# A change to a kernel

A Trainium2 kernel in raw Bass. Each change is traced through the code before it is run; then its result is given, and at the end why.

## The inputs

From the reference program:

~~~python
D_MODEL = 1024
BATCH = 1
SEQ = 256
DEPTH = 1
GRID_W = 64
CTX_LEN = 256
HEAD_DIM = 64
ATTN_HEADS = 8
ATTN_KV_HEADS = 2
GQA_GROUP = ATTN_HEADS // ATTN_KV_HEADS
RET_HEADS = 8
ATTN_WIDTH = ATTN_HEADS * HEAD_DIM
KV_WIDTH = ATTN_KV_HEADS * HEAD_DIM
RET_WIDTH = RET_HEADS * HEAD_DIM
MIX_WIDTH = ATTN_WIDTH + RET_WIDTH
IN_PROJ_WIDTH = ATTN_WIDTH + 2 * KV_WIDTH + 4 * RET_WIDTH
SPLITS = (ATTN_WIDTH, ATTN_WIDTH + KV_WIDTH, ATTN_WIDTH + 2 * KV_WIDTH,
          ATTN_WIDTH + 2 * KV_WIDTH + RET_WIDTH, ATTN_WIDTH + 2 * KV_WIDTH + 2 * RET_WIDTH,
          ATTN_WIDTH + 2 * KV_WIDTH + 3 * RET_WIDTH)
FFN_HIDDEN = -(-8 * D_MODEL // (3 * 256)) * 256
N_MOD = 6
QBLOCK = 128
RET_CHUNK = 128
ROPE_BASE = 10000.0
ATTN_SCALE = HEAD_DIM ** -0.5
EPS = 1e-6
D_MIX = D_MODEL
HGRN_W = D_MIX // 2
CONV_W = D_MIX - HGRN_W
HGRN_HEADS = 4
HGRN_DV = HGRN_W // HGRN_HEADS
HGRN_DK = 128
HGRN_F = HGRN_HEADS * HGRN_DK
CONV_GROUPS = 8
CONV_K = 3
CHUNK = 64
def setup_inputs(seed=0):
    out = dict(first_inputs(seed))
    for name, value in second_inputs(seed + 1).items():
        if name != "x":
            out[name + "_2"] = value
    return out
def setup_inputs(seed=0):
    import zlib
    import numpy as np
    out = dict(_drawn_inputs(seed))
    spreads = {}
    factors = {'g_post_mix': 2.733,
     'g_post_ffn': 2.841,
     'q_norm_g': 8.0,
     'k_norm_g': 8.0,
     'ffn1_norm_2': 5.902,
     'mix_norm_2': 2.919,
     'lb_param_2': 8.0,
     'hgrn_out_norm_2': 8.0,
     'xattn_norm_2': 8.0,
     'mem_norm_2': 8.0,
     'ffn2_norm_2': 24.046,
     'final_norm_2': 8.085}
    for name, (base, spread) in spreads.items():
        noise = np.random.default_rng([zlib.crc32(name.encode()), seed]).standard_normal(out[name].shape)
        drawn = base * np.exp(spread * noise) if base else spread * noise
        out[name] = __import__('jax').numpy.asarray(drawn.astype(out[name].dtype))
    for name, factor in factors.items():
        out[name] = (out[name] * factor).astype(out[name].dtype)
    return out
~~~

## The kernel

This version passes the check below. Parts that the changes do not touch are left out, as marked.

~~~python
from contextlib import ExitStack
import numpy as np
import concourse.bass as bass
from concourse import mybir
F32 = mybir.dt.float32
F32R = mybir.dt.float32r
I32 = mybir.dt.int32
ALU = mybir.AluOpType
ACT = mybir.ActivationFunctionType
AX = mybir.AxisListType
P = 128
T = 256
TB = T // P
D = 1024
KC = D // P
HD = 64
HEADS = 8
# ... lines 18 to 20 left out
FFN = 2816
UP = FFN // 256
HG_HEADS = 4
MEM_HEADS = 4
MEM_HD = D // MEM_HEADS
EPS = 1e-6
UNIT = 2048
# ... lines 28 to 45 stand in the diff
N_MOD = 24
# ... lines 47 to 54 stand in the diff
    for _ in range(MODS_BEHIND.get(_v, 0)):
# ... lines 56 to 61 left out
def mods_behind(v):
    u = RAW_AT[("w", v)] + 1
    mods = []
    while STREAM[u][0] == "mod":
# ... lines 66 to 78 stand in the diff
_at = 0
# ... lines 80 to 92 left out
def shape_constants():
    i = np.arange(P, dtype=np.float32)
    ident = np.eye(P, dtype=np.float32)
# ... lines 96 to 101 left out
    rows = lambda a: np.broadcast_to(a, (P, a.shape[-1]))
    ctx_dist = np.stack([T - 1 - i, T - 1 - (i + P), i, i + P], axis=1)
    inv = (10000.0 ** (-np.arange(HD // 4, dtype=np.float32) / (HD // 4))).astype(np.float32)
    row, col = np.floor(t / 64), t % 64
# ... lines 106 to 127 left out
    def streamed(self, name, bank):
        self.of[name] = (bank, self.fills[bank], None)
        self.fills[bank] += 1
    def signalled(self, name, bank):
        self.of[name] = (bank, self.fills[bank], self.signals[bank])
        self.fills[bank] += 1
        self.signals[bank] += 1
FIRST_T = [(stage, 2 * half + e) for half in range(2) for stage in ("xT", "ctxT") for e in range(2)]
def plan_banks():
    plan = BankPlan()
# ... lines 138 to 146 left out
        for tb in range(TB):
# ... lines 148 to 153 left out
        for tb in range(TB):
# ... lines 155 to 170 left out
    for tb in range(TB):
# ... lines 172 to 175 left out
    for tb in range(TB):
        plan.streamed(("qr", tb), 1 + tb)
    plan.signalled(("kaT", 0), 0)
    for tb in range(TB):
        plan.streamed(("gr", tb), 5 + tb)
    for q in range(2):
        plan.signalled(("qaT", q), 3 + q)
    for q in range(2):
# ... lines 184 to 193 stand in the diff
    plan.streamed(("ret", 1), 2)
    for r in range(HEADS):
        plan.signalled(("ret_scores", r), 1 + 2 * (r % 2))
    for c in range(2):
        for tb in range(TB):
# ... lines 199 to 206 left out
    values(1, [5, 7])
# ... lines 208 to 213 stand in the diff
            plan.streamed((part, tb), bank)
# ... lines 215 to 226 left out
    for blk in range(TB):
        plan.signalled(("decay", LEVELS, blk), [4, 7][blk])
# ... lines 229 to 234 stand in the diff
        for tb in range(TB):
            plan.streamed(("mix2_out", tb, c), tb * 2 + c)
    four_transposes("xattT")
    for c in range(2):
# ... lines 239 to 244 stand in the diff
        plan.signalled(("mprobsT", h), 5 + h % 2)
    for half in range(2):
        for tb in range(TB):
# ... lines 248 to 250 left out
        for tb in range(TB):
# ... lines 252 to 255 left out
def two_blocks_kernel(nc, io):
    plan = plan_banks()
# ... lines 258 to 260 left out
    def sem(name):
        if name not in named:
            named[name] = sems.enter_context(nc.semaphore(name))
        return named[name]
    with sems, stack:
        def sb(name, shape, dt=F32):
            return stack.enter_context(nc.sbuf_tensor(name, shape, dt))
        raw = sb("raw", [P, RING, UNIT])
        w_hi = sb("w_hi", [P, RING, UNIT], F32R)
        w_lo = sb("w_lo", [P, RING, UNIT], F32R)
# ... lines 271 to 276 left out
        memT_hi = over.enter_context(nc.sbuf_tensor("memT_hi", [P, KC, T], F32R))
        over.close()
        rows = sb("rows", [P, TB, D])
        memT_lo = sb("memT_lo", [P, KC, T], F32R)
        memKT = sb("memKT", [P, KC, T])
        memV = sb("memV", [P, TB, D])
# ... lines 283 to 292 left out
        mod_row = sb("mod_row", [P, 512])
# ... lines 294 to 298 left out
        ident = fixed[:, 0:P]
        ones = fixed[:, P:2 * P]
        def col(name, a=0, b=None):
            lo, hi = COLS[name]
            return cols[:, lo + a:(lo + b if b is not None else hi)]
# ... lines 304 to 338 left out
        krn = carve(at, TB, 512); y_mix = carve(at, TB, D); at += 1024
        qrn = carve(at, TB, 512); at += 1024
# ... lines 341 to 346 stand in the diff
        silu_gr = carve(at, TB, 512); tables = carve(at, 4, TB * HD); at += 1024
# ... lines 348 to 357 left out
        row_inv = sb("row_inv", [P, 16])
# ... lines 359 to 371 left out
        silu_zg = carve(at, TB, 512); at += 1024
# ... lines 373 to 379 stand in the diff
        qk_dec = [xn[:, b, :] for b in range(2)]
        mq = carve(0, TB, D)
        mqT = carve(2048, KC, T)
        mprobs = carve(4096, 2, T)
        mprobsT = carve(4608, 2, 4 * P)
        bank = [stack.enter_context(nc.psum_tensor(f"bank{b}", [P, 512], F32)) for b in range(8)]
        bank_full = [sem(f"bank{b}_full") for b in range(8)]
        bank_read = [sem(f"bank{b}_read") for b in range(8)]
        raw_ready = [sem(f"raw_ready{s}") for s in range(RING)]
        mod_used = sem("mod_used")
        hi_ready = sem("hi_ready")
        split_ready = sem("split_ready")
        split_used = sem("split_used")
        def free(eng, name):
            b, k, _ = plan.of[name]
            if k:
                eng.wait_ge(bank_read[b], k)
            return bank[b]
        def filled(eng, name):
            b, _, s = plan.of[name]
            eng.wait_ge(bank_full[b], s + 1)
            return bank[b]
        def read_out(eng, name):
            b, k, _ = plan.of[name]
            eng.wait_ge(bank_read[b], k + 1)
        def bank_of(name):
            return bank[plan.of[name][0]]
# ... lines 407 to 410 left out
        def raw_free(sp, u):
            kind, n = STREAM[u - RING]
            if kind == "w":
                sp.wait_ge(split_ready, n + 1)
# ... lines 415 to 418 left out
        def over_heads(ap, n, d):
            return ap.unsqueeze(1).to_broadcast([P, n, d])
        def product_done(eng, name, c):
# ... lines 422 to 428 stand in the diff
        def x_added(name, tb):
            return lambda eng: [read_out(eng, (*name, tb, c)) for c in range(2)]
# ... lines 431 to 433 left out
        def _(sp):
# ... lines 435 to 437 left out
            sp.dma_start(cols[:], io["cols"]).then_inc(sem("cols_loaded"), 16)
            sp.dma_start(fixed[:], io["fixed"]).then_inc(sem("fixed_loaded"), 16)
            for u in range(HEAD_UNITS):
                if u >= RING:
                    raw_free(sp, u)
                sp.dma_start(raw[:, u % RING, :], io["weights"][u]).then_inc(raw_ready[u % RING], 16)
# ... lines 444 to 446 left out
            for u in range(HEAD_UNITS, HEAD_UNITS + RING):
                raw_free(sp, u)
                sp.dma_start(raw[:, u % RING, :], io["weights"][u]).then_inc(raw_ready[u % RING], 16)
            assert first % RING == 0
            with sp.Fori(0, first // RING - 1) as i:
                for j in range(RING):
                    u0 = HEAD_UNITS + RING + j
                    sp.wait_ge(split_ready, i * RING + (W_REG + j + 1))
                    sp.dma_start(raw[:, u0 % RING, :], io["weights"][bass.ds(i * RING + u0, 1)].rearrange("a p n -> (a p) n"))\
                        .then_inc(raw_ready[u0 % RING], 16)
            for tb in range(TB):
                sp.wait_ge(sem("out_ready"), tb + 1)
                sp.dma_start(io["out"][tb], xn[:, tb, :]).then_inc(sem("stored"), 16)
            sp.wait_ge(sem("stored"), 16 * TB)
        @block.scalar
        def _(act):
            def high_part(v_slot, u_slot, loads, used, waits=True):
# ... lines 464 to 468 left out
            def split_to(n):
                while split[0] < min(n, N_W):
                    v = split[0]
                    u = RAW_AT[("w", v)]
                    high_part(v % RING, u % RING, 16 * (u // RING + 1), v - RING + 1, v >= RING)
                    split[0] += 1
            def used(v):
                act.wait_ge(split_used, v + 1)
# ... lines 477 to 482 left out
            def norm_stats(src, ready):
                ready(act)
                n = norms[0]
                norms[0] += 1
                if n:
                    act.wait_ge(sem("norm_rstd"), n)
                act.activation(squares_out[0], src[:, 0, :], ACT.Square, accum_out=ssq[:, 0:1]).then_inc(sem("norm_ss_a"), 1)
                act.wait_ge(sem("norm_ss_a"), n + 1)
                act.wait_ge(sem("norm_ss_v"), n + 1)
                act.activation(rms[:, :], ssq[:, :], ACT.Sqrt, scale=1.0 / D, bias=eps[:, 0:1]).then_inc(sem("norm_rms"), 1)
                act.wait_ge(sem("norm_rstd"), n + 1)
            squares_out = [memV[:, 0, :]]
            def norm_scale(src, dst):
                act.activation(dst[:, 0, :], src[:, 0, :], ACT.Copy, scale=rstd[:, 0:1]).then_inc(sem("xn_a"), 1)
            def split_T(stage, gain=None, shifted=False, hi=hT_hi, n=4, qs=None, first=0):
                for q in qs or range(n):
# ... lines 499 to 507 left out
                    else:
                        act.activation(hi[:, 2 * q, :], b[:, 0:T], ACT.Copy, scale=gain[:, 2 * q:2 * q + 1])
                        act.activation(hi[:, 2 * q + 1, :], b[:, T:2 * T], ACT.Copy, scale=gain[:, 2 * q + 1:2 * q + 2])\
                            .then_inc(sem("T_hi"), 1)
# ... lines 512 to 517 stand in the diff
                    filled(act, ("modT", g - 1))
# ... lines 519 to 521 left out
            act.activation(silu_c[:, :, 0:2], col("cond").rearrange("p (k c) -> p k c", c=2), ACT.Silu).then_inc(sem("silu_c"), 1)
            act.activation(lg_rows[:, :], col("decay_rows"), ACT.Exp).then_inc(sem("lg_exp"), 1)
            act.activation(lg_pairs[:, :], col("decay_pairs"), ACT.Exp).then_inc(sem("lg_exp"), 1)
            norm_stats(x, lambda e: e.wait_ge(sem("x_loaded"), 16))
            norm_scale(x, xn)
            norm_stats(ctx_in, lambda e: e.wait_ge(sem("ctx_loaded"), 16))
# ... lines 528 to 536 left out
            for fb in range(2):
                for jb in range(TB):
                    a = act.activation(ctx_decay[:, 2 * fb + jb, :], lg_rows[:, 8 * fb:8 * fb + 8], ACT.Exp,
                                       scale=c1("ctx_dist", 2 * fb + jb, 2 * fb + jb + 1))
                    a.then_inc(sem("ctx_decay"), 1)
            norm_stats(mem_in, lambda e: e.wait_ge(sem("mem_loaded"), 16))
# ... lines 543 to 588 left out
            ins.then_inc(read_sem(("kaT", 0)), 1)
# ... lines 590 to 596 stand in the diff
            for tb in range(TB):
# ... lines 598 to 606 stand in the diff
                if r >= 2:
                    read_out(act, ("ret_scores", r - 2))
                act.activation(decay_mats[r % 2], decay_arg, ACT.Exp).then_inc(sem("decay_mat"), 1)
            def query_decays(r):
                if r:
                    act.wait_ge(sem("q_decayed"), r)
# ... lines 613 to 639 stand in the diff
                    decays(0)
# ... lines 641 to 643 left out
            act.wait_ge(sem("att_step"), 2 * HEADS)
# ... lines 645 to 647 left out
            for r in range(2, HEADS):
# ... lines 649 to 660 stand in the diff
            for tb in range(TB):
                act.wait_ge(sem("ret_centred"), tb + 1)
                act.activation(probs[:, tb, :], xn[:, tb, 512:1024], ACT.Square).then_inc(sem("ret_sq"), 1)
# ... lines 664 to 691 left out
            def ffn(f):
                up, dn = W_UP[f], W_DN[f]
                def silu_gate(c, before):
                    act.wait_ge(split_used, before)
                    for tb in range(TB):
                        act.activation(gate[:, c % 3, tb, :], bank[(c % 3) * 2 + tb][:, 0:256], ACT.Silu,
                                       scale=rstd[:, tb:tb + 1] if f else 1.0)\
# ... lines 699 to 728 left out
            def pre_norm(stage, ready, gain, following):
                split_to(following + 2)
                split_T(stage, gain)
                norm_stats(x, ready)
                split_to(following + 3)
# ... lines 734 to 742 left out
            post_norm(("down", 0), 1)
# ... lines 744 to 758 stand in the diff
            act.wait_ge(sem("lb_diff"), 1)
# ... lines 760 to 816 left out
            act.wait_ge(sem("hgrn_ss"), TB)
# ... lines 818 to 829 stand in the diff
                for q in (2 * c, 2 * c + 1):
# ... lines 831 to 836 stand in the diff
                    act.wait_ge(sem("neg_max"), 16 + s + 1)
                    if h:
                        filled(act, ("mprobsT", h - 1))
# ... lines 840 to 851 stand in the diff
            norm_stats(x, x_added(("down", 2), 0))
        @block.vector
        def _(dve):
# ... lines 855 to 862 left out
            def low_part(v_slot, u_slot, count, n=slice(0, UNIT), last=True):
                dve.wait_ge(hi_ready, count)
                ins = dve.tensor_tensor(w_lo[:, v_slot, n], raw[:, u_slot, n], w_hi[:, v_slot, n].bitcast(F32), ALU.subtract)
                if last:
                    ins.then_inc(split_ready, 1)
            def low_to(n):
                while lows[0] < min(n, N_W):
                    v = lows[0]
                    low_part(v % RING, RAW_AT[("w", v)] % RING, v + 1)
                    lows[0] += 1
# ... lines 873 to 876 left out
            def norm_stats(src, ready):
                ready(dve)
                n = norms[0]
                norms[0] += 1
                dve.tensor_tensor_reduce(out=squares_out[0], in0=src[:, 1, :], in1=src[:, 1, :], scale=1.0, scalar=0.0,
                                         op0=ALU.mult, op1=ALU.add, accum_out=ssq[:, 1:2]).then_inc(sem("norm_ss_v"), 1)
                dve.wait_ge(sem("norm_rms"), n + 1)
                dve.reciprocal(rstd[:, :], rms[:, :]).then_inc(sem("norm_rstd"), 1)
                dve.wait_ge(sem("norm_rstd"), n + 1)
# ... lines 886 to 891 left out
                def whole(name, shift, hi, lo):
                    a, s = shift
                    b = filled(dve, name)
                    buf = shift_buf(shifts[0])
                    if shifts[0] >= 2:
                        read_out(dve, shifted_names[shifts[0] - 2])
                    for e in range(2):
                        k = 2 * name[1] + e
                        ins = dve.tensor_scalar(buf[:, e, :], b[:, e * T:(e + 1) * T], a[:, k:k + 1], s[:, k:k + 1],
                                                ALU.mult, ALU.add)
                    ins.then_inc(sem("full_T"), 1)
                    shifted_names.append(name)
                    shifts[0] += 1
# ... lines 905 to 1065 left out
            def negative_max(s, name, n, scale):
                b = filled(dve, name)
                chain(dve.reduce_max(row_max[:, s:s + 1], b[:, 0:n], AX.X))
                dve.tensor_scalar(row_max[:, s:s + 1], row_max[:, s:s + 1], -scale, None, ALU.mult).then_inc(sem("neg_max"), 1)
# ... lines 1070 to 1076 stand in the diff
                filled(dve, ("krT", 1))
                for tb in range(TB):
# ... lines 1079 to 1091 stand in the diff
                    mod_columns(2)
                if s in (2 * HEADS - 3, 2 * HEADS - 1):
                    decay_of((s - (2 * HEADS - 3)) // 2)
            for r in range(HEADS):
# ... lines 1096 to 1112 left out
                                                   op0=ALU.mult, op1=ALU.mult)
# ... lines 1114 to 1121 stand in the diff
                    chain(dve.tensor_tensor(gain_col[:, 1, :], mod[:, 40:48, 0], col("g_post_ffn"), ALU.mult))
                    dve.tensor_tensor(a_ffn[:, :], a_ffn[:, :], col("g_pre_ffn"), ALU.mult)
                if r in (3, 5):
                    g = (r - 3) // 2
                    dve.tensor_tensor(gain_diag[g].rearrange("p (k t) -> p k t", t=P), over_heads(ident, KC, P),
                                      heads_bc(gain_col[:, g, :], KC, P), ALU.mult).then_inc(sem("gain_diag"), 1)
                if r == 1:
                    for tb in range(TB):
                        hi_seen[0] += 1
                        dve.wait_ge(sem("T_hi"), hi_seen[0])
# ... lines 1132 to 1138 stand in the diff
                chain(dve.reduce_sum(row_max[:, tb * 8:tb * 8 + 8], heads(b[:, :]), AX.X))
# ... lines 1140 to 1184 left out
            def pre_norm(stage, ready, gain, following):
                split_T(stage, gain)
                low_to(following + 2)
                norm_stats(x, ready)
                low_to(following + 3)
# ... lines 1190 to 1242 left out
            pre_norm("ffn1T", x_added(("down", 0), 1), col("ffn1_norm"), W_UP[1])
# ... lines 1244 to 1250 stand in the diff
            dve.wait_ge(sem("lb_exp"), 1)
# ... lines 1252 to 1306 left out
            for level in range(LEVELS + 1):
# ... lines 1308 to 1317 left out
                if level == 4:
                    dve.wait_ge(split_used, W_IN2 + 10)
# ... lines 1320 to 1347 left out
            split_T("mix2oT", n=2)
# ... lines 1349 to 1360 stand in the diff
            inv = row_inv[:, 0:8].rearrange("p (h b) -> p h b", b=TB)
# ... lines 1362 to 1376 left out
            dve.wait_ge(sem("final_loaded"), 16)
# ... lines 1378 to 1381 left out
        def _(pe):
            def three(out, hi, lo, rhi, rlo, start, stop):
                pe.matmul(out, hi, rhi, start=start, stop=False)
                pe.matmul(out, hi, rlo, start=False, stop=False)
                return pe.matmul(out, lo, rhi, start=False, stop=stop)
            def unit(v, ready, tiles, ks, n, first, last, before={}):
                pe.wait_ge(split_ready, ready)
# ... lines 1389 to 1398 left out
            def project(v, names, tiles=None, halves=(0, 1), ready=None):
                tiles = tiles or [(hT_hi, hT_lo, 0), (hT_hi, hT_lo, 1)]
                for n, half in enumerate(halves):
                    if ready:
                        ready(half)
                    if n == 0:
                        outs = [free(pe, name) for name in names]
                    unit(v + n, v + n + 1, [(*t, o) for t, o in zip(tiles, outs)], range(4 * half, 4 * half + 4), 512,
                         n == 0, n == 1)
# ... lines 1408 to 1495 left out
            for part, units, tiles in [("kr", 2, both), ("vr", 2, both), ("kava", 1, both), ("qa", 2, both[:2]), ("qr", 2, both[:2]),
                                       ("gr", 2, both[:2])]:
                for e in range(units):
# ... lines 1499 to 1519 left out
                    if j < 10:
# ... lines 1521 to 1539 stand in the diff
                    pe.wait_ge(split_ready, v + 1)
                    outs = [(free(pe, ("memV", c, tb)) if half == 0 else bank_of(("memV", c, tb))) for tb in range(TB)]
                    for tb in range(TB):
                        t = slice(tb * P, (tb + 1) * P)
                        for e in range(4):
                            k = 4 * half + e
                            w = slice(e * 512, (e + 1) * 512)
                            ins = three(outs[tb][:, :], memT_hi[:, k, t], memT_lo[:, k, t], w_hi[:, v % RING, w],
                                        w_lo[:, v % RING, w], k == 0, k == KC - 1)
# ... lines 1549 to 1558 stand in the diff
                    read_out(pe, (name, q))
            for q in range(4):
                read_out(pe, ("memT", q))
            def scores(s):
                h, tb = s // 2, s % 2
                j, kv = h % GROUP, h // GROUP
                b = free(pe, ("scores", s))
                pe.matmul(b[:, :], qaT[:, j, tb * P:(tb + 1) * P], kaT[:, kv, :],
                          start=True, stop=True).then_inc(full_sem(("scores", s)), 1)
            def weighted(s):
                h, tb = s // 2, s % 2
                kv = h // GROUP
                read_out(pe, ("probsT", s))
                j = h % GROUP
                b = free(pe, ("att", tb))
                for kb, tile in enumerate((2, 3, 0, 1)):
                    ins = pe.matmul(b[:, j * P:(j + 1) * P], kava[:, tile, kv * P:(kv + 1) * P],
                                    probsT[:, s % 2, kb * P:(kb + 1) * P], start=(h == 0 and kb == 0),
                                    stop=(h == HEADS - 1 and kb == 3))
                ins.then_inc(sem("att_step"), 1)
            def retained(r):
# ... lines 1580 to 1582 left out
                for ib in range(TB):
# ... lines 1584 to 1587 left out
                    for fb in range(2):
# ... lines 1589 to 1616 stand in the diff
# ... lines 1617 to 1619 left out
            def mix_out(half, c):
# ... lines 1621 to 1626 left out
            retention_scores(0)
# ... lines 1628 to 1634 stand in the diff
                if q % 2 == 0:
# ... lines 1636 to 1653 left out
            def ffn(f, stage):
# ... lines 1655 to 1684 left out
                def down(k):
                    pe.wait_ge(split_ready, dn + k + 1)
# ... lines 1687 to 1699 left out
                    ins.then_inc(split_used, 1)
# ... lines 1701 to 1704 left out
            def take(products, n):
                for _ in range(n):
                    next(products)
# ... lines 1708 to 1714 left out
            transpose_x("ffn1T", added(("down", 0)))
# ... lines 1716 to 1721 stand in the diff
            z(2, "zi")
# ... lines 1723 to 1796 left out
            for blk in range(TB):
# ... lines 1798 to 1803 left out
                        ins = pe.matmul(b[:, d], crossT[:, d], hv[:, 0, d], start=False, stop=True)
# ... lines 1805 to 1816 stand in the diff
                read_out(pe, ("mix2oT", q))
# ... lines 1818 to 1821 left out
            def mem_queries(c):
                for tb in range(TB):
                    read_out(pe, ("mq", tb, c))
                for q in (2 * c, 2 * c + 1):
                    transposes("mqT", mq, qs=[q])
            project(W_Q + 2, [("mq", tb, 1) for tb in range(TB)], ready=lambda half: mem_queries(0) if half else None)
            def mem_scores(h):
                for tb in range(TB):
                    b = free(pe, ("mscores", h, tb))
                    for e in range(2):
                        ins = pe.matmul(b[:, 0:T], mqT[:, 2 * h + e, tb * P:(tb + 1) * P], memKT[:, 2 * h + e, :],
                                        start=(e == 0), stop=(e == 1))
                    ins.then_inc(full_sem(("mscores", h, tb)), 1)
            def mem_weighted(h):
                read_out(pe, ("mprobsT", h))
                for tb in range(TB):
                    b = free(pe, ("matt", h // 2, tb))
                    for mb in range(TB):
                        ins = pe.matmul(b[:, (h % 2) * MEM_HD:(h % 2 + 1) * MEM_HD],
                                        mprobsT[:, h % 2, (mb * TB + tb) * P:(mb * TB + tb + 1) * P],
                                        memV[:, mb, h * MEM_HD:(h + 1) * MEM_HD], start=(mb == 0), stop=(mb == 1))
# ... lines 1843 to 1858 stand in the diff
                for mb in range(TB):
                    for tb in range(TB):
# ... lines 1861 to 1867 stand in the diff
            transposes("mattT", xn)
# ... lines 1869 to 1872 left out
def lay_out(a):
    f = lambda name: np.asarray(a[name])
    halves = lambda w: [w[512 * h:512 * h + 512].reshape(4, P, -1).transpose(1, 0, 2).reshape(P, UNIT) for h in range(2)]
    whole = lambda w: w.reshape(KC, P, 256).transpose(1, 0, 2).reshape(P, UNIT)
    def project(w, halves_order=(0, 1)):
        return [halves(w[:, c:c + 512])[h] for c in range(0, w.shape[1], 512) for h in halves_order]
# ... lines 1879 to 1884 left out
    cut = lambda w, at: w[:, at:at + 512]
# ... lines 1886 to 1892 stand in the diff
    w += [halves(w_out[:, c:c + 512])[h] for h in range(2) for c in range(0, D, 512)]
    w += values[0:2]
# ... lines 1895 to 1904 stand in the diff
    col = lambda v: v.reshape(-1, P).T
# ... lines 1906 to 1928 left out
def kernel(**inputs):
# ... lines 1930 to 1933 left out
    io = {name[3:]: nc.dram_tensor(name, v.shape, mybir.dt.from_np(v.dtype), kind="ExternalInput").ap()
# ... lines 1935 to 1940 left out
~~~

## The check

Each version is built for the chip and then run in the instruction-level simulator with its race detector on. The run must end, and the outputs must be finite and agree with the reference within bounds. A version can fail by a data race, a semaphore race, a deadlock, NaN or inf, wrong values, a read of memory that it has not written, or a refusal by the build. The simulator fills memory that was never written with NaN and refuses most reads of bytes that still belong to an earlier tile.

## Change 1, to the kernel above

~~~diff
--- before.py
+++ after.py
@@ -28,18 +28,22 @@
 RING = 3
 LEVELS = 7
 W_IN = 0
-W_KV = W_IN + 11
-W_OUT = W_KV + 4
+W_OUT = W_IN + 11
 W_V = [W_OUT + 4, 0]
 W_UP = [W_V[0] + 2, 0, 0]
 W_DN = [W_UP[0] + 2 * UP, 0, 0]
 W_V[1] = W_DN[0] + UP
 W_UP[1] = W_V[1] + 2
 W_DN[1] = W_UP[1] + 2 * UP
-W_IN2 = W_DN[1] + UP
+W_KEY = [W_DN[1] + UP, 0, 0, 0]
+W_IN2 = W_KEY[0] + 1
 W_OUT2 = W_IN2 + 14
-W_Q = W_OUT2 + 4
-W_O = W_Q + 4
+W_KEY[1] = W_OUT2 + 2
+W_OUT2B = W_KEY[1] + 1
+W_Q = W_OUT2B + 2
+W_KEY[2] = W_Q + 4
+W_KEY[3] = W_KEY[2] + 1
+W_O = W_KEY[3] + 1
 W_UP[2] = W_O + 4
 W_DN[2] = W_UP[2] + 2 * UP
 N_W = W_DN[2] + UP
@@ -47,8 +51,8 @@
 MOD_K = 8
 STREAM = [("mod", m) for m in range(6)] + [("w", W_IN), ("mod", 6), ("mod", 7), ("w", W_IN + 1)]
 MODS_BEHIND = {W_IN + 2: 2, W_IN + 3: 2, W_IN + 4: 2, W_IN + 5: 2, W_IN + 7: 1, W_IN + 8: 1, W_IN + 9: 1, W_IN + 10: 1,
-               W_KV: 2, W_KV + 1: 2}
-W_REG = W_OUT + RING + 1
+               W_OUT: 2, W_OUT + 1: 2}
+W_REG = W_OUT + 2
 _m = MOD_K
 for _v in range(W_IN + 2, W_REG):
     STREAM.append(("w", _v))
@@ -66,13 +70,9 @@
         mods.append(STREAM[u][1])
         u += 1
     return mods
-BEHIND_SCORES, BEHIND_WEIGHTED = 1, 2
-HEAD_QUANTA = 2
-KEY_STEPS = {6: 0, 11: 1}
-HIGH_STEPS = {0: W_KV + 2, 6: W_KV + 3, 11: W_OUT}
-LOW_STEPS = {1: (W_KV + 2, 0), 2: (W_KV + 2, 1), 7: (W_KV + 3, 0), 8: (W_KV + 3, 1), 12: (W_OUT, 0), 13: (W_OUT, 1)}
-HIGH_HEADS = {2: W_OUT + 1}
-LOW_HEADS = {2: W_OUT + 1}
+AHEAD = 3
+HIGH_STEPS = {0: W_OUT + 2}
+LOW_STEPS = {2: (W_OUT + 2, 0), 3: (W_OUT + 2, 1)}
 MOD_STEP, MOD_T_STEP = 1, 3
 VALUES_AHEAD = (13, 8)
 COLS = {}
@@ -184,10 +184,8 @@
         plan.signalled(("qrT", q), 3 + q)
     plan.signalled(("modT", 2), 7)
     for s in range(2 * HEADS):
-        plan.signalled(("scores", s), s % 2)
+        plan.signalled(("scores", s), [0, 1, 3][s % 3])
         plan.signalled(("probsT", s), 2)
-    for u in range(4):
-        plan.streamed(("memK", u), 6 + u % 2)
     plan.streamed(("att", 0), 4)
     plan.streamed(("att", 1), 5)
     plan.streamed(("ret", 0), 0)
@@ -208,6 +206,7 @@
     four_transposes("ffn1T", (4, 6, 2, 3))
     ffn(1)
     four_transposes("mix2T")
+    plan.streamed(("memK", 0), 3)
     for part, banks in [("zf", [0, 1]), ("zq", [2, 3]), ("zi", [0, 1]), ("zc", [2, 3]), ("zu", [0, 1]),
                         ("zb", [2, 3]), ("zg", [0, 1])]:
         for tb, bank in enumerate(banks):
@@ -229,6 +228,7 @@
     plan.signalled("cross", 5)
     for blk in range(TB):
         plan.signalled(("hgrn", blk), [4, 7][blk])
+    plan.streamed(("memK", 1), 4)
     plan.signalled(("mix2oT", 0), 6)
     plan.signalled(("mix2oT", 1), 5)
     for c in range(2):
@@ -239,6 +239,8 @@
         for tb in range(TB):
             plan.streamed(("mq", tb, c), tb * 2 + c)
     transposes("mqT", 4)
+    plan.streamed(("memK", 2), 1)
+    plan.streamed(("memK", 3), 3)
     for h in range(MEM_HEADS):
         for tb in range(TB):
             plan.signalled(("mscores", h, tb), [4, 7][tb])
@@ -341,6 +343,7 @@
         qan = carve(at, TB, 512); at += 1024
         k_fb = carve(at, 2, TB, 512)
         ret_p, probs = carve(at, 2, 2 * T), carve(at + 1024, 2, 512); at += 2048
+        prob_bufs = [probs[:, 0, :], probs[:, 1, :], krn[:, 0, :]]
         gain_diag = [krn.rearrange("p a n -> p (a n)"), qan.rearrange("p a n -> p (a n)")]
         decay_mats.append(probs[:, 0, 0:384])
         rope_a, rope_b = carve(at, 512), carve(at + 512, 512); probsT = carve(at, 2, 4 * P); at += 1024
@@ -373,7 +376,7 @@
         hkT, hqT = carve(at, 8 * P), carve(at + 1024, 8 * P); at += 2048
         scT = carve(at, 8 * P); at += 1024
         crossT = carve(at, 4 * P); at += 512
-        head_row = rows[:, 1, 0:512]
+        head_row = mod_row[:, 0:512]
         lb_p = carve(at, 2, 512); lb = carve(at + 1024, 512); one_lb = carve(at + 1536, 512); at += 2048
         hgrn_sq = lb_p[:, 0, :]
         level_mask = const2[:, (LEVELS + 2) * P:].rearrange("p (l t) -> p l t", t=P)
@@ -422,7 +425,7 @@
             if name[0] == "down" and c == 0:
                 eng.wait_ge(sem("down_half"), name[1] + 1)
                 return
-            last = {"mix_out": W_OUT + 2, "mix2_out": W_OUT2 + 2, "mem_out": W_O + 1}
+            last = {"mix_out": W_OUT + 2, "mix2_out": W_OUT2B, "mem_out": W_O + 1}
             step = {"mix_out": 1, "mix2_out": 1, "mem_out": 2}
             unit = W_DN[name[1]] + UP - 1 if name[0] == "down" else last[name[0]] + step[name[0]] * c
             eng.wait_ge(split_used, unit + 1)
@@ -512,6 +515,9 @@
             shifts = [0]
             def copy_out(name, dst, func=ACT.Copy, n=512, scale=1.0):
                 act.activation(dst, bank_of(name)[:, 0:n], func, scale=scale).then_inc(read_sem(name), 1)
+            def keys_out(u):
+                used(W_KEY[u])
+                copy_out(("memK", u), memKT[:, 2 * u:2 * u + 2, :].rearrange("p a t -> p (a t)"))
             def mod_row_out(g):
                 act.wait_ge(mod_used, MOD_K * (g + 1))
                 if g:
@@ -590,7 +596,7 @@
             used(W_IN + 8)
             for tb in range(TB):
                 copy_out(("qr", tb), staged[:, 2 + tb, :])
-            split_to(W_KV + 2)
+            split_to(W_OUT + 2)
             queries_out("qaT", qaT)
             act.wait_ge(sem("rope_done"), 6)
             used(W_IN + 10)
@@ -598,9 +604,9 @@
                 copy_out(("gr", tb), silu_gr[:, tb, :])
             def attention_probs(s):
                 act.wait_ge(sem("neg_max"), s + 1)
-                if s >= 2:
-                    filled(act, ("probsT", s - 2))
-                act.activation(probs[:, s % 2, :], bank_of(("scores", s))[:, :], ACT.Exp, scale=HD ** -0.5,
+                if s >= AHEAD:
+                    filled(act, ("probsT", s - AHEAD))
+                act.activation(prob_bufs[s % AHEAD], bank_of(("scores", s))[:, :], ACT.Exp, scale=HD ** -0.5,
                                bias=row_max[:, s:s + 1], accum_out=row_sum[:, s:s + 1]).then_inc(read_sem(("scores", s)), 1)
             def decays(r):
                 act.wait_ge(sem("decay_arg"), r + 1)
@@ -613,27 +619,22 @@
                 act.activation(q_dec[:, 0, :], c1("from_start"), ACT.Exp, scale=lg_pairs[:, r // 2:r // 2 + 1])
                 act.activation(q_dec[:, 1, :], c1("to_end"), ACT.Exp, scale=lg_pairs[:, 4 + r // 2:5 + r // 2])\
                     .then_inc(sem("q_dec"), 1)
-            def keys_out(u):
-                used(W_KV + u)
-                copy_out(("memK", u), memKT[:, 2 * u:2 * u + 2, :].rearrange("p a t -> p (a t)"))
             def values_out(c):
                 used(W_V[c] + 1)
                 for tb in range(TB):
                     copy_out(("memV", c, tb), memV[:, tb, c * 512:(c + 1) * 512])
-            attention_probs(0)
-            attention_probs(1)
+            for s in range(AHEAD):
+                attention_probs(s)
             queries_out("qrT", qrT)
             for s in range(2 * HEADS):
                 b = filled(act, ("probsT", s))
                 if s >= 2:
                     act.wait_ge(sem("att_step"), s - 1)
                 act.activation(probsT[:, s % 2, :], b[:, :], ACT.Copy).then_inc(read_sem(("probsT", s)), 1)
-                if s + 2 < 2 * HEADS:
-                    attention_probs(s + 2)
+                if s + AHEAD < 2 * HEADS:
+                    attention_probs(s + AHEAD)
                 if s in HIGH_STEPS:
                     split_to(HIGH_STEPS[s] + 1)
-                if s in KEY_STEPS:
-                    keys_out(KEY_STEPS[s])
                 if s == MOD_T_STEP - 1:
                     mod_row_out(2)
                 if s == 2 * HEADS - 2:
@@ -649,12 +650,6 @@
                 decays(r)
                 if r % 2 == 0:
                     query_decays(r)
-                if r == 2:
-                    keys_out(2)
-                if r in HIGH_HEADS:
-                    split_to(HIGH_HEADS[r] + 1)
-            keys_out(3)
-            split_to(W_OUT + 3)
             act.activation(silu_gr[:].rearrange("p a n -> p (a n)"), silu_gr[:].rearrange("p a n -> p (a n)"), ACT.Silu)\
                 .then_inc(sem("silu_gr"), 1)
             load_table(ACT.Sqrt)
@@ -744,15 +739,18 @@
             split_to(W_UP[1] + 1)
             pre_norm("ffn1T", x_added(("down", 0), 0), col("ffn1_norm"), W_UP[1])
             values_out(1)
-            act.dma_start(rows[:, 0, :], io["final_norm"].to_broadcast([P, D])).then_inc(sem("final_loaded"), 16)
             ffn(1)
-            split_to(W_IN2 + 2)
+            split_to(W_IN2 + 1)
             used(W_DN[1] + UP - 1)
             for dst, src, name in [(const2, io["const2"], "const2_loaded"),
                                    (lb_p.rearrange("p a n -> p (a n)"), io["lb_param"].to_broadcast([P, D]), "lb_loaded"),
                                    (head_row, io["hgrn_out_norm"].to_broadcast([P, 512]), "head_row_loaded")]:
                 act.dma_start(dst, src).then_inc(sem(name), 16)
-            pre_norm("mix2T", x_added(("down", 1), 0), col("mix_norm"), W_IN2)
+            split_T("mix2T", col("mix_norm"))
+            split_to(W_IN2 + 2)
+            norm_stats(x, x_added(("down", 1), 0))
+            keys_out(0)
+            split_to(W_IN2 + 3)
             act.wait_ge(sem("const2_loaded"), 16)
             act.activation(sums_r[:].rearrange("p l t -> p (l t)"), const2[:, 0:(LEVELS + 2) * P], ACT.Copy)\
                 .then_inc(sem("sums_ready"), 1)
@@ -818,12 +816,14 @@
             act.activation(head_rms[:, 0:8], head_ss[:, 0:8], ACT.Sqrt, scale=1.0 / P, bias=eps[:, 0:1])\
                 .then_inc(sem("hgrn_rms"), 1)
             split_T("mix2oT", n=2)
-            pre_norm("xattT", x_added(("mix2_out",), 0), col("xattn_norm"), W_OUT2 + 4)
+            keys_out(1)
+            split_to(W_OUT2B + 2)
+            pre_norm("xattT", x_added(("mix2_out",), 0), col("xattn_norm"), W_Q)
             load_table(ACT.Exp)
             split_to(W_Q + 4)
             for c in range(2):
                 if c:
-                    split_to(W_O + 2)
+                    split_to(W_KEY[2] + 1)
                 used(W_Q + 2 * c + 1)
                 for tb in range(TB):
                     copy_out(("mq", tb, c), mq[:, tb, c * 512:(c + 1) * 512], scale=rstd[:, tb:tb + 1])
@@ -831,6 +831,7 @@
                     b = filled(act, ("mqT", q))
                     act.activation(mqT[:, 2 * q:2 * q + 2, :].rearrange("p a t -> p (a t)"), b[:, :], ACT.Copy)\
                         .then_inc(read_sem(("mqT", q)), 1)
+            split_to(W_KEY[3] + 1)
             for h in range(MEM_HEADS):
                 for tb in range(TB):
                     s = TB * h + tb
@@ -840,12 +841,15 @@
                     act.activation(mprobs[:, tb, :], bank_of(("mscores", h, tb))[:, 0:T], ACT.Exp, scale=MEM_HD ** -0.5,
                                    bias=row_max[:, s:s + 1], accum_out=row_sum[:, s:s + 1])\
                         .then_inc(read_sem(("mscores", h, tb)), 1)
+                if h in (1, 2):
+                    keys_out(h + 1)
                 b = filled(act, ("mprobsT", h))
                 if h >= 2:
                     act.wait_ge(sem("matt_step"), h - 1)
                 act.activation(mprobsT[:, h % 2, :], b[:, :], ACT.Copy).then_inc(read_sem(("mprobsT", h)), 1)
-                if h == 0:
-                    split_to(W_O + 3)
+                if h < 3:
+                    split_to(W_O + h + 1)
+            act.dma_start(rows[:, 0, :], io["final_norm"].to_broadcast([P, D])).then_inc(sem("final_loaded"), 16)
             split_T("mattT")
             pre_norm("ffn2T", x_added(("mem_out",), 0), col("ffn2_norm"), W_O + 4)
             ffn(2)
@@ -1070,7 +1074,7 @@
             def normalise(s):
                 read_out(dve, ("scores", s))
                 chain(dve.reciprocal(row_inv[:, s:s + 1], row_sum[:, s:s + 1]))
-                dve.tensor_scalar(probs[:, s % 2, :], probs[:, s % 2, :], row_inv[:, s:s + 1], None, ALU.mult)\
+                dve.tensor_scalar(prob_bufs[s % AHEAD], prob_bufs[s % AHEAD], row_inv[:, s:s + 1], None, ALU.mult)\
                     .then_inc(sem("probs_ready"), 1)
             def retention_queries():
                 read_out(dve, ("qr", 1))
@@ -1079,13 +1083,13 @@
                     rope(staged[:, 2 + tb, :], c1("rope_cos", tb * HD, (tb + 1) * HD), c1("rope_sin", tb * HD, (tb + 1) * HD),
                          heads(qrn[:, tb, :]), HEADS, (krn[:, 0, :], krn[:, 1, :]))
             retention_queries()
-            low_to(W_KV + 2)
-            for s in range(2):
+            low_to(W_OUT + 2)
+            for s in range(AHEAD):
                 negative_max(s, ("scores", s), 512, HD ** -0.5)
             for s in range(2 * HEADS):
                 normalise(s)
-                if s + 2 < 2 * HEADS:
-                    negative_max(s + 2, ("scores", s + 2), 512, HD ** -0.5)
+                if s + AHEAD < 2 * HEADS:
+                    negative_max(s + AHEAD, ("scores", s + AHEAD), 512, HD ** -0.5)
                 if s in LOW_STEPS:
                     low_half(*LOW_STEPS[s])
                 if s == MOD_T_STEP + 1:
@@ -1114,8 +1118,6 @@
                 ins.then_inc(read_sem(("ret_scores", r)), 1)
                 if r + 2 < HEADS:
                     decay_of(r + 2)
-                if r in LOW_HEADS:
-                    low_to(LOW_HEADS[r] + 1)
                 if r == 3:
                     dve.tensor_tensor(gain_col[:, 0, :], mod[:, 16:24, 0], col("g_post_mix"), ALU.mult)
                     dve.tensor_scalar(a_ffn[:, :], mod[:, 32:40, 0], 1.0, None, ALU.add)
@@ -1132,7 +1134,6 @@
                         t = slice(tb * P, (tb + 1) * P)
                         dve.tensor_tensor(hT_lo[:, 0:4, t], bank_of(("att", tb))[:, :].rearrange("p (a t) -> p a t", t=P),
                                           hT_hi[:, 0:4, t].bitcast(F32), ALU.subtract).then_inc(read_sem(("att", tb)), 1)
-            low_to(W_OUT + 3)
             dve.wait_ge(sem("ret_step"), HEADS)
             for tb in range(TB):
                 b = bank_of(("ret", tb))
@@ -1244,7 +1245,10 @@
             ffn(1)
             low_to(W_IN2 + 1)
             add_to_x(("down", 1), 0.5)
-            pre_norm("mix2T", x_added(("down", 1), 1), col("mix_norm"), W_IN2)
+            split_T("mix2T", col("mix_norm"))
+            low_to(W_IN2 + 2)
+            norm_stats(x, x_added(("down", 1), 1))
+            low_to(W_IN2 + 3)
             dve.wait_ge(sem("lb_loaded"), 16)
             chain(dve.tensor_tensor(lb, lb_p[:, 0, :], lb_p[:, 1, :], ALU.max))
             dve.tensor_tensor(lb_p[:], lb_p[:], over_heads(lb, 2, 512), ALU.subtract).then_inc(sem("lb_diff"), 1)
@@ -1349,12 +1353,11 @@
             low_to(W_Q + 1)
             add_to_x(("mix2_out",))
             pre_norm("xattT", x_added(("mix2_out",), 1), col("xattn_norm"), W_Q)
-            low_to(W_O + 2)
+            low_to(W_KEY[2] + 1)
             for h in range(MEM_HEADS):
                 for tb in range(TB):
                     negative_max(TB * h + tb, ("mscores", h, tb), T, MEM_HD ** -0.5)
-                if h == 1:
-                    low_to(W_O + 3)
+                low_to(W_KEY[3] + 1 + h)
             for tb in range(TB):
                 read_out(dve, ("mscores", MEM_HEADS - 1, tb))
             chain(dve.reciprocal(row_inv[:, 0:8], row_sum[:, 0:8]))
@@ -1521,19 +1524,18 @@
                         for m in mods_behind(W_IN + j + 2):
                             mod_unit(m)
                     j += 1
-            def memory_products():
-                for u in range(4):
-                    v = W_KV + u
-                    pe.wait_ge(split_ready, v + 1)
-                    b = free(pe, ("memK", u))
-                    for i in range(2):
-                        for k in range(KC):
-                            w = slice(k * 256 + i * P, k * 256 + (i + 1) * P)
-                            ins = three(b[:, i * T:(i + 1) * T], w_hi[:, v % RING, w], w_lo[:, v % RING, w], memT_hi[:, k, :],
-                                        memT_lo[:, k, :], k == 0, k == KC - 1)
-                            if i == 1 and k == KC - 1:
-                                ins.then_inc(split_used, 1)
-                            yield
+            def key_products(u):
+                v = W_KEY[u]
+                pe.wait_ge(split_ready, v + 1)
+                b = free(pe, ("memK", u))
+                for i in range(2):
+                    for k in range(KC):
+                        w = slice(k * 256 + i * P, k * 256 + (i + 1) * P)
+                        ins = three(b[:, i * T:(i + 1) * T], w_hi[:, v % RING, w], w_lo[:, v % RING, w], memT_hi[:, k, :],
+                                    memT_lo[:, k, :], k == 0, k == KC - 1)
+                        if i == 1 and k == KC - 1:
+                            ins.then_inc(split_used, 1)
+                        yield
             def value_products(c):
                 for half in range(2):
                     v = W_V[c] + half
@@ -1549,10 +1551,6 @@
                             if tb == 1 and e == 3:
                                 ins.then_inc(split_used, 1)
                             yield
-            products = memory_products()
-            def fill(quanta):
-                for _ in range(quanta):
-                    next(products)
             pe.wait_ge(sem("keys_padded"), 1)
             for name, n in (("krT", 2), ("kaT", 1), ("qaT", 2)):
                 for q in range(n):
@@ -1589,28 +1587,27 @@
                         ins = pe.matmul(o, q_decayed[:, fb, ib * P:(ib + 1) * P], state[:, fb, r, :],
                                         start=False, stop=(fb == 1))
                 ins.then_inc(sem("ret_step"), 1)
-            scores(0)
-            scores(1)
+            for s in range(AHEAD):
+                scores(s)
             pe.wait_ge(sem("rope_done"), 8)
             transposes("qrT", qrn, 2)
             for s in range(2 * HEADS):
-                if s + 2 < 2 * HEADS:
-                    scores(s + 2)
-                fill(BEHIND_SCORES)
-                if s:
-                    weighted(s - 1)
-                fill(BEHIND_WEIGHTED)
+                if s + AHEAD < 2 * HEADS:
+                    scores(s + AHEAD)
+                if s >= 2:
+                    weighted(s - 2)
                 if s == MOD_STEP:
-                    for m in mods_behind(W_KV + 1):
+                    for m in mods_behind(W_OUT + 1):
                         mod_unit(m)
                 if s == MOD_T_STEP:
                     mod_T(2)
                 pe.wait_ge(sem("probs_ready"), s + 1)
                 b = free(pe, ("probsT", s))
                 for kb in range(4):
-                    ins = pe.transpose(b[:, kb * P:(kb + 1) * P], probs[:, s % 2, kb * P:(kb + 1) * P], ident)
+                    ins = pe.transpose(b[:, kb * P:(kb + 1) * P], prob_bufs[s % AHEAD][:, kb * P:(kb + 1) * P], ident)
                 ins.then_inc(full_sem(("probsT", s)), 1)
-            weighted(2 * HEADS - 1)
+            for s in (2 * HEADS - 2, 2 * HEADS - 1):
+                weighted(s)
             def retention_scores(r):
                 b = free(pe, ("ret_scores", r))
                 for jb in range(TB):
@@ -1628,7 +1625,6 @@
             for r in range(HEADS):
                 if r + 1 < HEADS:
                     retention_scores(r + 1)
-                fill(HEAD_QUANTA)
                 retained(r)
             mix_out(0, 0)
             for q in range(4):
@@ -1716,6 +1712,7 @@
             take(values, 16 - VALUES_AHEAD[1])
             ffn(1, "ffn1T")
             transpose_x("mix2T", added(("down", 1)))
+            take(key_products(0), 16)
             z = lambda k, part: project(W_IN2 + 2 * k, [(part, 0), (part, 1)], ready=input_ready("mix2T") if k == 0 else None)
             z(0, "zf")
             z(1, "zq")
@@ -1805,12 +1802,13 @@
                 ins.then_inc(full_sem(("hgrn", blk)), 1)
             pe.wait_ge(sem("conv_lo"), 2)
             def mix2_out(half, c):
-                v = W_OUT2 + 2 * (1 - half) + c
+                v = (W_OUT2 if half else W_OUT2B) + c
                 outs = [(free(pe, ("mix2_out", tb, c)) if half == 1 else bank_of(("mix2_out", tb, c))) for tb in range(TB)]
                 unit(v, v + 1, [(hT_hi, hT_lo, tb, outs[tb]) for tb in range(TB)], range(4 * half, 4 * half + 4), 512,
                      half == 1, half == 0)
             mix2_out(1, 0)
             mix2_out(1, 1)
+            take(key_products(1), 16)
             pe.wait_ge(sem("hgrn_out"), TB)
             transposes("mix2oT", xn, 2)
             for q in range(2):
@@ -1843,16 +1841,7 @@
                 ins.then_inc(sem("matt_step"), 1)
             for q in range(2):
                 read_out(pe, ("mqT", q))
-            mem_scores(0)
-            mem_queries(1)
-            for h in range(MEM_HEADS):
-                if h == 1:
-                    for q in range(2, 4):
-                        read_out(pe, ("mqT", q))
-                if h + 1 < MEM_HEADS:
-                    mem_scores(h + 1)
-                if h:
-                    mem_weighted(h - 1)
+            def probs_T(h):
                 for tb in range(TB):
                     read_out(pe, ("mscores", h, tb))
                 b = free(pe, ("mprobsT", h))
@@ -1861,7 +1850,33 @@
                         ins = pe.transpose(b[:, (mb * TB + tb) * P:(mb * TB + tb + 1) * P], mprobs[:, tb, mb * P:(mb + 1) * P],
                                            ident)
                 ins.then_inc(full_sem(("mprobsT", h)), 1)
-            mem_weighted(MEM_HEADS - 1)
+            keys = [key_products(u) for u in range(4)]
+            for u in range(2):
+                read_out(pe, ("memK", u))
+            mem_scores(0)
+            mem_queries(1)
+            take(keys[2], 10)
+            mem_scores(1)
+            probs_T(0)
+            take(keys[2], 6)
+            take(keys[3], 3)
+            for q in range(2, 4):
+                read_out(pe, ("mqT", q))
+            read_out(pe, ("memK", 2))
+            mem_scores(2)
+            for c in range(2):
+                for tb in range(TB):
+                    read_out(pe, ("memV", c, tb))
+            mem_weighted(0)
+            probs_T(1)
+            take(keys[3], 13)
+            mem_weighted(1)
+            read_out(pe, ("memK", 3))
+            mem_scores(3)
+            probs_T(2)
+            mem_weighted(2)
+            probs_T(3)
+            mem_weighted(3)
             for half in range(2):
                 for tb in range(TB):
                     read_out(pe, ("matt", half, tb))
@@ -1886,7 +1901,7 @@
     kr, vr, qa, qr, gr = (cut(w_in, at) for at in (1280, 1792, 0, 768, 2304))
     w = project(kr) + project(vr) + [whole(w_in[:, 512:768])] + project(qa) + project(qr) + project(gr)
     w_kv = f("w_kv_mem_2")[0]
-    w += [whole(w_kv[:, c:c + 256]) for c in range(0, D, 256)]
+    keys = [whole(w_kv[:, c:c + 256]) for c in range(0, D, 256)]
     values = project(w_kv[:, D:])
     w_out = f("w_out")[0]
     w_out = np.concatenate([w_out[:512].reshape(KV_HEADS, GROUP, HD, D).transpose(1, 0, 2, 3).reshape(512, D), w_out[512:]])
@@ -1895,10 +1910,12 @@
     w += swiglu(f("w_ffn_in")[0][:, :FFN], f("w_ffn_in")[0][:, FFN:], f("w_ffn_out")[0])
     w += values[2:4]
     w += swiglu(f("ffn1_gate_2")[0], f("ffn1_up_2")[0], f("ffn1_down_2")[0])
+    w += keys[0:1]
     for at in (512, 0, 1024, 2560, 3072, 2048, 1536):
         w += project(cut(w_in2, at))
-    w += [halves(f("w_out_2")[0][:, c:c + 512])[h] for h in (1, 0) for c in range(0, D, 512)]
-    w += project(f("w_q_mem_2")[0]) + project(f("w_o_mem_2")[0])
+    w_out2 = [halves(f("w_out_2")[0][:, c:c + 512])[h] for h in (1, 0) for c in range(0, D, 512)]
+    w += w_out2[0:2] + keys[1:2] + w_out2[2:4]
+    w += project(f("w_q_mem_2")[0]) + keys[2:4] + project(f("w_o_mem_2")[0])
     w += swiglu(f("ffn2_gate_2")[0], f("ffn2_up_2")[0], f("ffn2_down_2")[0])
     mods = [f("w_mod")[0][k * P:(k + 1) * P, g * UNIT:(g + 1) * UNIT] for g in range(N_MOD // MOD_K) for k in range(MOD_K)]
     units = {"w": w, "mod": mods}
~~~

### Trace

1. The diff in order:
- Constants: `W_KV` goes, `W_OUT = 11`, and `W_KEY[0..3]` are spread through later units. `MODS_BEHIND` and `W_REG` move. `AHEAD = 3` replaces the key step tables.
- Bank plan: `scores` goes from banks `s % 2` to `[0, 1, 3][s % 3]`. `memK` 0 to 3 take banks 3, 4, 1, 3 at later places.
- SBUF: `prob_bufs` adds `krn[:, 0, :]`, and `head_row` moves to `mod_row`.
- `product_done`: the mix2_out unit becomes `W_OUT2B`.
- Scalar: `keys_out` moves, three probabilities are issued ahead, and the splits and the `final_norm` load move.
- Vector: `normalise` uses three buffers, and the lows move.
- Tensor: `key_products(u)`, three scores ahead, `weighted(s - 2)`, and a written-out memory attention.
- Host: the weight order follows the units.

2. Unit numbers. `W_REG = W_OUT + 2 = 13`. Mods total 8 (`MOD_K`) + 4*2 + 4*1 + 2*2 = 24, which equals `N_MOD`. The head of the stream is 13 + 24 = 37 units, where the old one was 19 + 24 = 43. The difference is 6, a multiple of `RING = 3`. `N_W` is unchanged, since the four key units only moved, so the remainder the loop covers also changes by 6. The assert on `first % RING` rests on an unseen definition of `first`, but residues modulo 3 are kept. In the register loop the unit `HEAD_UNITS + RING + j` replaces weight `W_REG + j` and waits for `split_ready` at `W_REG + j + 1`. The two agree.

3. Host order against constants. After ffn1_2 comes `keys[0:1]` = `W_KEY[0]`, then 14 units from `W_IN2`, then `w_out2[0:2]` = `W_OUT2`, `keys[1:2]` = `W_KEY[1]`, `w_out2[2:4]` = `W_OUT2B`, four q units, `keys[2:4]`, and four o units. `mix2_out(1, c)` takes `W_OUT2 + c` and `mix2_out(0, c)` takes `W_OUT2B + c`. `product_done` takes `W_OUT2B + c`. These match.

4. Storage lifetimes. `memT_hi` was entered in `over`, closed just before `rows` was allocated, so `rows` can lie on its bytes, and the keys now read `memT_hi` until `keys[3]`. Does a load overwrite it? The `final_norm` DMA into `rows[:, 0, :]` is issued by Scalar after the h loop, and that loop contains `keys_out(3)` at h = 2, which does `used(W_KEY[3])`. `head_row` is now in `mod_row`. No printed write to `rows` comes early.

5. `prob_bufs[2] = krn[:, 0, :]`. `retention_queries()` passes `krn[:, 0, :]` to `rope` as scratch. Scalar writes `prob_bufs[2]` only after `neg_max` reaches 3, which the Vector engine increments after that `rope`. The increment follows on an in-order queue, though whether the last `rope` read is itself waited for lies in `rope`, which is left out.

6. Banks of the three scores issued ahead. Question: is bank 3 free when `scores(2)` wants it? The plan lines, in order, are:
- `plan.signalled(("qaT", q), 3 + q)`: qaT 0 is in bank 3. Let its fill index there be n.
- `plan.signalled(("qrT", q), 3 + q)`: qrT 0 is in bank 3, with fill index n + 1.
- `plan.signalled(("scores", s), [0, 1, 3][s % 3])`: s = 0 goes to bank 0, s = 1 to bank 1, and s = 2 to bank 3 with fill index n + 2.

`free` does `eng.wait_ge(bank_read[b], k)` with k the fill index. Therefore `scores(2)` waits for `bank_read[3] >= n + 2`. `read_out` waits for k + 1 on the same semaphore, so each fill contributes one increment. Value n + 2 therefore includes the read of qrT 0.

7. Who produces that read? Scalar's `queries_out("qrT", qrT)` reads the transposes that Tensor writes. Tensor's order after the change is:

`for s in range(AHEAD): scores(s)`
`pe.wait_ge(sem("rope_done"), 8)`
`transposes("qrT", qrn, 2)`

Trip s = 0 takes bank 0 and s = 1 takes bank 1. Neither involves qrT. Trip s = 2 blocks in `free` for n + 2, while the qrT 0 transpose stands behind it in Tensor's own instruction stream. Bank 3 has been read n + 1 times at most at this point, through the qaT 0 copy.

8. Could another increment of `bank_read[3]` fill the gap? Every later fill of bank 3 (scores 5, ret_scores 1, and so on) is written by Tensor after this wait, and its reader waits for it. `modT` 2 has bank 7. Scalar adds a second knot: `for s in range(AHEAD): attention_probs(s)` precedes `queries_out("qrT", qrT)`, and `attention_probs(2)` waits for `neg_max >= 3`. The Vector engine reaches that only after `filled(dve, ("scores", 2))`, so Scalar cannot read qrT 0 even if it were written. Neither side can release the other.

In the old code `scores(0)` and `scores(1)` used banks 0 and 1 only, so the same code order never met bank 3.

9. Remaining places, briefly. Later bank-3 turns within the loop (s = 5 waits for the scores 2 read) would be consistent with `attention_probs(2)`. In the memory attention, `memK` 2 on bank 1 and `memK` 3 on bank 3 follow the mq fills at `tb * 2 + c`. `mem_scores(0)` is preceded by `read_out` of `memK` 0 and 1. `probs_T(1)` follows `mem_weighted(0)`, with no circular wait in the printed lines. `keys_out(1)` uses bank 4, planned after hgrn 0, and its products are issued after that blk loop. No further fault outranks step 8.

10. The forecast is a stop on every schedule. Tensor waits at `scores(2)` for `bank_read[3]` to count the qrT 0 read. That read needs a transpose queued after the wait. Scalar waits for `neg_max` 3, and Vector, which would raise it, waits for `scores(2)`. This happens in the first attention steps, before any output, and before any value produced by the later changes could matter.

Verdict before the run: it deadlocks (chance of passing: 3 in 100).

### Result

The version deadlocked.

~~~text
DeadlockException: Deadlock detected!
simulate(): machine quiescent with 26 timeline(s) still parked — deadlock:
  core 0 I-132: parked on SemWait { wait: SyncWait { sync_type: semaphore, id: 119, ant_name: Some("mod_used"), wait_mode: sem_ge_imm, wait_value: Some(23), wait_reg: None }, receive_overhead_ns: 0 }
  core 0 I-1575: parked on SemWait { wait: SyncWait { sync_type: semaphore, id: 103, ant_name: Some("bank3_full"), wait_mode: sem_ge_imm, wait_value: Some(5), wait_reg: None }, receive_overhead_ns: 7 }
  core 0 I-332: parked on SemWait { wait: SyncWait { sync_type: semaphore, id: 149, ant_name: Some("neg_max"), wait_mode: sem_ge_imm, wait_value: Some(3), wait_reg: None }, receive_overhead_ns: 8 }
[cut]
~~~

## Trying a fix

Steps 6 to 8 found it: `neg_max` 3 is Scalar at `attention_probs(2)`, and `bank3_full` 5 is likely Vector at `negative_max(2)`; the list is cut. The plan must take bank 3 in Tensor's order, scores 2 before qrT 0, which leaves every engine's order alone.

~~~diff
--- before.py
+++ after.py
@@ -181,9 +181,12 @@
     for q in range(2):
         plan.signalled(("qaT", q), 3 + q)
+    for s in range(AHEAD):
+        plan.signalled(("scores", s), [0, 1, 3][s % 3])
     for q in range(2):
         plan.signalled(("qrT", q), 3 + q)
     plan.signalled(("modT", 2), 7)
     for s in range(2 * HEADS):
-        plan.signalled(("scores", s), [0, 1, 3][s % 3])
+        if s >= AHEAD:
+            plan.signalled(("scores", s), [0, 1, 3][s % 3])
         plan.signalled(("probsT", s), 2)
     plan.streamed(("att", 0), 4)
~~~

`scores(2)` now waits only for the qaT 0 read, and the qrT 0 transpose waits for `attention_probs(2)`, which Scalar issues before `queries_out("qrT", qrT)`. `scores(5)` then waits for the qrT 0 read, which stands earlier in Scalar's stream than its own needs. The risk lies behind the first stop: whether the left-out splits reach `W_KEY[1]` before `key_products(1)`, and whether `krn` and the late reads of `memT_hi` are free of races. Chance of passing: 77 in 100.

The patched version passed the check.

The run confirms that giving scores 2 its turn on bank 3 before qrT 0 removes the stop, in the simulator only; the patched version was not run on a chip. It cures the fault and keeps all of the change. It gives up some freedom: the qrT 0 transpose now has to wait until `attention_probs(2)` has read the bank. The forecast's doubts over left-out splits, `krn` and the late reads of `memT_hi` did not come true in the simulator. The printed code shows no second place to mend.

## Why change 1 failed

The rule is that the fills of one bank must be planned in the order in which the program can complete them. `free` turns a fill's place in `plan_banks` into a count of reads, so a fill planned behind another cannot start before that other fill has been written and read. Before the change the scores kept to banks 0 and 1, so their place after qrT in the plan never met Tensor's order.

`mod_used` at 23 is likely a load behind mod 22, which Tensor would consume at `MOD_STEP`, a follower of the cycle.

A chip would hang too, since engines wait only on semaphores here, and the Trainium skill's page "Debugging Trainium Hangs" names unsatisfiable semaphore waits as a cause.

The trace in hindsight. Steps 6 to 8 decided it and hold. Recounted: 24 mods, 37 against 43 head units, a wait for n + 2 against at most n + 1 reads.

Step 2 rested on the unseen `first`, step 4 on the partly printed `over` allocations, step 5 on the body of `rope`, and step 7 on the unseen body of `queries_out`. The failing run stopped too early to settle steps 4 and 9. The patched version carries the lines of step 4 and the memory attention of step 9 unchanged and passed the check, which supports them for the simulator only. In step 9, the wait of s = 5 for the scores 2 read belongs to the failing plan; in the patched version the fill just before scores 5 on bank 3 is qrT 0.

To carry over. When work is issued further ahead or its results move to another PSUM bank, find the fill planned just before it on that bank and check that neither the producer nor the reader of that fill has to wait for the new work, be it through a semaphore or through its place in an engine's program.
